# A change to a kernel

A Trainium2 kernel in Tile. Each change is traced through the code before it is run; then its result is given, and at the end why.

## The inputs

From the reference program:

~~~python
D_MODEL = 1024
BATCH = 1
SEQ = 256
DEPTH = 2
MEM_LEN = 256
D_RG = 1024
RG_BLOCKS = 4
RG_BLOCK = D_RG // RG_BLOCKS
RG_C = 8.0
CONV_W = 4
D_ML = 1024
ML_HEADS = 4
ML_HEAD_DIM = D_ML // ML_HEADS
ML_CHUNK = 128
D_XA = 1024
XA_HEADS = 4
XA_HEAD_DIM = D_XA // XA_HEADS
N_BRANCH = 3
N_IN = 2 * D_RG + 2 * D_ML + 2 * ML_HEADS + D_XA + N_BRANCH * D_MODEL
D_FF = 3584
N_EXPERTS = 8
TOP_K = 2
MOE_BLOCK = 128
N_DENSE = (DEPTH + 1) // 2
N_MOE = DEPTH // 2
EPS = 1e-6
GRID_W = 64
CTX_LEN = 256
HEAD_DIM = 64
ROPE_BASE = 10000.0
NORM_EPS = 1e-6
NEG_INF = -1e30
Q_BLOCK = 128
DIFF_HEADS = 4
DIFF_WIDTH = DIFF_HEADS * 2 * HEAD_DIM
NA_HEADS = 8
NA_WIDTH = NA_HEADS * HEAD_DIM
NA_MAX_ROWS = 8
NA_COLS = 16
AB_Q_COLS = DIFF_WIDTH + NA_WIDTH
AB_IN = 3 * DIFF_WIDTH + 3 * NA_WIDTH
AB_OUT = DIFF_WIDTH + NA_WIDTH
GQA_HEADS = 16
GQA_KV_HEADS = 4
GQA_GROUP = GQA_HEADS // GQA_KV_HEADS
SWA_WINDOW = 128
C_Q_COLS = GQA_HEADS * HEAD_DIM
C_KV_COLS = GQA_KV_HEADS * HEAD_DIM
def setup_inputs(seed=0):
    out = dict(first_inputs(seed))
    for name, value in second_inputs(seed + 1).items():
        if name != "x":
            out[name + "_2"] = value
    return out
def setup_inputs(seed=0):
    import zlib
    import numpy as np
    out = dict(_drawn_inputs(seed))
    spreads = {}
    factors = {'rg_b_a': 8.0,
     'rg_b_x': 4.862,
     'ml_b_i': 64.0,
     'mem_norm_g': 7.4,
     'norm_g_2': 8.0,
     'diff_lambda_2': 8.0,
     'diff_sub_g_2': 8.0,
     'na_rpb_2': 8.0,
     'attn_sinks_2': 8.0,
     'final_g_2': 32.132}
    for name, (base, spread) in spreads.items():
        noise = np.random.default_rng([zlib.crc32(name.encode()), seed]).standard_normal(out[name].shape)
        drawn = base * np.exp(spread * noise) if base else spread * noise
        out[name] = jnp.asarray(drawn.astype(out[name].dtype))
    for name, factor in factors.items():
        out[name] = (out[name] * factor).astype(out[name].dtype)
    return out
~~~

## The kernel

This version passes the check below. Parts that the changes do not touch are left out, as marked.

~~~python
import math
from contextlib import ExitStack
import numpy as np
import concourse.bass as bass
from concourse import mybir
F32 = mybir.dt.float32
F32R = mybir.dt.float32r
I32 = mybir.dt.int32
U32 = mybir.dt.uint32
AF = mybir.ActivationFunctionType
OP = mybir.AluOpType
AX = mybir.AxisListType
D = 1024
S = 256
KT = 8
EPS = 1e-6
NEG = -1e30
# ... lines 18 to 23 stand in the diff
        "norm_g_2", "diff_sub_g_2", "final_g_2"]
DIRECT = ["w_in", "rg_w_a", "rg_w_x", "ml_w_q", "ml_w_k", "ml_w_v", "ml_b_i", "ml_b_f", "w_kv", "w_br_rg",
          "w_br_ml", "w_br_xa", "w_out", "ffn_w1", "ffn_w3", "ffn_w2", "router_w", "router_b", "moe_w1",
          "moe_w3", "moe_w2", "c_2", "c_ctx_2", "w_in_ab_2", "w_out_ab_2", "diff_lambda_2", "na_rpb_2", "w_in_c_2",
          "w_out_c_2", "attn_sinks_2", "ffn_w1_2", "ffn_w3_2", "ffn_w2_2"]
def constants():
    p = np.arange(128)
    parts = {}
    parts["ident"] = np.eye(128)
# ... lines 33 to 40 left out
    late = {}
    first, parts = parts, late
    parts["slots"] = np.broadcast_to(np.arange(256), (128, 256))
# ... lines 44 to 67 left out
    at, tables = {}, []
    for group in (first, late):
# ... lines 70 to 73 left out
        tables.append(np.ascontiguousarray(np.concatenate(list(group.values()), axis=1).astype(np.float32)))
    return at, tables
class Kernel:
    def __init__(self, tc, A, shapes, out, const_at, stop=None):
        self.tc, self.nc, self.A, self.out, self.const_at, self.stop = tc, tc.nc, A, out, const_at, stop
# ... lines 79 to 83 left out
    def vec(self, name, *idx):
        off, shape = self.vec_at[name]
        lead = shape[:-1]
        per = shape[-1] // 128
        flat = 0
        for i, n in enumerate(lead):
            flat = flat * n + (idx[i] if i < len(idx) else 0)
        return self.vecs[:, off + flat * per: off + (flat + 1) * per]
    def const(self, name):
        off, n = self.const_at[name]
        return self.consts[:, off:off + n]
    def load(self, src, nk, n, k0=0, c0=0):
        raw = self.rawp.tile([128, 2048], F32, name="raw")
        v = raw[:, :nk * n].rearrange("p (k n) -> p k n", k=nk)
        self.nc.sync.dma_start(v, src[k0 * 128:(k0 + nk) * 128, c0:c0 + n].rearrange("(k p) n -> p k n", p=128))
        return v
    def split(self, view, a, b):
        nc = self.nc
        hi = self.hip.tile([128, a, b], F32R, name="hi", tag="hi")
        lo = self.lop.tile([128, a, b], F32R, name="lo", tag="lo")
        nc.scalar.copy(hi, view)
        nc.vector.tensor_sub(lo, view, hi.bitcast(F32))
        return hi, lo
    def bank(self, tag="a"):
        return self.psum.tile([128, 2, 256], F32, name="ps_" + tag, tag=tag)
    def big(self, name, dt=F32):
        return self.actp.tile([128, KT, S], dt, name=name, tag="big")
    def act_pair(self, name):
        return self.big(name + "h", F32R), self.big(name + "l", F32R)
    def proj(self, out, w, x, nk=KT, start=True, stop=True, skip=False):
# ... lines 114 to 116 left out
        for k in range(nk):
            for b in (xh, xl):
                nc.tensor.matmul(out, wh[:, k, :], b[:, k, :], start=start and n == 0, stop=False,
                                 skip_group_check=skip)
                n += 1
        for k in range(nk):
            nc.tensor.matmul(out, wl[:, k, :], xh[:, k, :], start=False, stop=stop and k == nk - 1,
                             skip_group_check=skip)
    def proj2(self, src, c0, x, tag="a"):
        ps = self.bank(tag)
        raw = self.load(src, KT, 256, c0=c0)
        for f in range(2):
            w = self.split(raw[:, :, f * 128:(f + 1) * 128], KT, 128)
            self.proj(ps[:, f, :], w, x)
        return ps
# ... lines 132 to 138 stand in the diff
        nc.vector.tensor_scalar(t[0].bitcast(I32), v.bitcast(I32), 1, None, op0=OP.arith_shift_right)
        nc.vector.tensor_scalar(t[0].bitcast(I32), t[0].bitcast(I32), -1, 0x5f3759df, op0=OP.mult, op1=OP.add)
        for _ in range(steps):
            nc.vector.tensor_mul(t[1], t[0], t[0])
            nc.vector.scalar_tensor_tensor(t[1], t[1], -0.5, v, op0=OP.mult, op1=OP.mult)
            nc.vector.scalar_tensor_tensor(t[0], t[1], 1.5, t[0], op0=OP.add, op1=OP.mult)
        return t[0]
    def spread(self, cols):
        nc = self.nc
        ps = self.bank("b")
        for t in range(2):
            dg = self.work.tile([128, 128], F32, name="diag", bufs=2)
            nc.vector.tensor_scalar(dg, self.ident, cols[:, t:t + 1], None, op0=OP.mult)
# ... lines 152 to 157 stand in the diff
            sq = self.pair("sq")
            nc.scalar.activation(sq, x[:, 2 * j:2 * j + 2, :], AF.Square)
            for i in range(2):
                for t in range(2):
                    nc.tensor.matmul(ps[:, 0, t:t + 1], sq[:, i, t * 128:(t + 1) * 128], self.ones[:, 0:1],
# ... lines 163 to 169 stand in the diff
        rstd = self.rms(x)
        rb = rstd[:, None, :].to_broadcast([128, 2, S])
        for j in range(4):
            xg = self.pair("xg")
            for i in range(2):
                f = 2 * j + i
                nc.vector.tensor_scalar(xg[:, i, :], x[:, f, :], g[:, f:f + 1], None, op0=OP.mult)
            nc.vector.tensor_mul(xg, xg, rb)
            s2 = slice(2 * j, 2 * j + 2)
            if shift is None:
                nc.scalar.copy(hi[:, s2, :], xg)
                nc.vector.tensor_sub(lo[:, s2, :], xg, hi[:, s2, :].bitcast(F32))
            else:
                for i in range(2):
                    f = 2 * j + i
                    nc.scalar.activation(hi[:, f, :], xg[:, i, :], AF.Identity, bias=shift[:, f:f + 1])
                    nc.vector.scalar_tensor_tensor(lo[:, f, :], xg[:, i, :], shift[:, f:f + 1],
                                                   hi[:, f, :].bitcast(F32), op0=OP.add, op1=OP.subtract)
        return hi, lo
    def log1p_exp_neg(self, out2, u, shape):
        nc = self.nc
        t = [self.row()[0:shape[0], 0:shape[1]] for i in range(3)]
        nc.vector.tensor_scalar(t[0], u, 2.0, None, op0=OP.add)
# ... lines 193 to 196 left out
        for k in (15, 13, 11, 9, 7, 5, 3):
            nc.vector.scalar_tensor_tensor(t[2], t[2], 1.0 / k, t[1], op0=OP.add, op1=OP.mult)
        nc.vector.scalar_tensor_tensor(out2, t[2], 1.0, t[0], op0=OP.add, op1=OP.mult)
    def setup(self):
        nc, A = self.nc, self.A
        self.vecs = self.persist.tile([128, self.n_vec], F32, name="vecs")
        self.consts = self.persist.tile([128, A["consts"].shape[1]], F32, name="consts")
        self.x = self.persist.tile([128, KT, S], F32, name="x")
# ... lines 205 to 207 left out
        self.ident, self.ones, self.eps = self.const("ident"), self.const("ones"), self.const("eps")
# ... lines 209 to 213 left out
    def tables(self):
# ... lines 215 to 226 left out
        nc.scalar.activation(t[0], t[0], AF.Exp, scale=-1.0)
        self.log1p_exp_neg(t[1], t[0], [128, 16])
        nc.vector.tensor_scalar(t[0], lam, -1.0, 0.0, op0=OP.mult, op1=OP.max)
        nc.vector.scalar_tensor_tensor(t[2], t[1], 2.0, t[0], op0=OP.mult, op1=OP.add)
# ... lines 231 to 234 left out
    def conv(self, pad, w, b, g, out):
        nc = self.nc
        for i in range(2):
            f = 2 * g + i
            nc.vector.tensor_scalar(out[:, i, :], pad[:, i, 3:3 + S], w(3)[:, f:f + 1], b[:, f:f + 1],
                                    op0=OP.mult, op1=OP.add)
            for k in range(3):
                nc.vector.scalar_tensor_tensor(out[:, i, :], pad[:, i, k:k + S], w(k)[:, f:f + 1], out[:, i, :],
                                               op0=OP.mult, op1=OP.add)
    def padded(self, ps):
        pad = self.b1.tile([128, 2, S + 4], F32, name="pad", bufs=2)
        self.nc.gpsimd.memset(pad[:, :, 0:3], 0.0)
        self.nc.scalar.copy(pad[:, :, 3:3 + S], ps)
        return pad
    def block_w(self, names, l, g):
        ts = []
        for n in names:
            t = self.b1.tile([128, 2, 256], F32, name="bd", bufs=4)
            self.nc.sync.dma_start(t, self.A[n][l, g].rearrange("(k p) n -> p k n", p=128))
            ts.append(t)
# ... lines 255 to 257 left out
        ps = self.bank()
# ... lines 259 to 263 left out
    def gate_rows(self, l, h):
        nc, W = self.nc, self.work
        raw = W.tile([128, KT, 8], F32, name="ifw", bufs=1)
        nc.sync.dma_start(raw, self.A["w_in"][l, :, 4096:4104].rearrange("(k p) n -> p k n", p=128))
        hi = W.tile([128, KT, 8], F32R, name="ifh", bufs=1)
        lo = W.tile([128, KT, 8], F32R, name="ifl", bufs=1)
        nc.scalar.copy(hi, raw)
        nc.vector.tensor_sub(lo, raw, hi.bitcast(F32))
        r = {n: self.row()[0:4, :] for n in ("i", "f", "u", "lp")}
        ps = self.bank("b")
        for j in range(2):
            self.proj(ps[0:4, j, :], (hi[:, :, 4 * j:4 * j + 4], lo[:, :, 4 * j:4 * j + 4]), h)
# ... lines 276 to 278 left out
        nc.scalar.activation(r["u"], r["u"], AF.Exp, scale=-1.0)
        self.log1p_exp_neg(r["lp"], r["u"], [4, S])
        nc.vector.tensor_scalar(r["f"], r["f"], 0.0, None, op0=OP.min)
        nc.vector.scalar_tensor_tensor(r["f"], r["lp"], -2.0, r["f"], op0=OP.mult, op1=OP.add)
        r.update({n: self.row()[0:4, :] for n in ("F", "a")})
        r.update({n: self.b1.tile([128, S], F32, name="row_" + n, bufs=1)[0:4, :] for n in ("M", "em")})
        ones = self.ones[0:4, :]
        nc.vector.tensor_tensor_scan(r["F"], ones, r["f"], 0.0, OP.mult, OP.add)
# ... lines 287 to 289 left out
        nc.vector.tensor_tensor_scan(r["M"], zero, r["a"], 0.0, OP.add, OP.max)
        nc.vector.tensor_add(r["F"], r["F"], r["M"])
        nc.scalar.activation(r["em"], r["F"], AF.Exp, scale=-1.0)
        pt = self.bank("b")
        for j in range(2):
            nc.tensor.transpose(pt[:, 0, 4 * j:4 * j + 4], r["a"][:, j * 128:(j + 1) * 128], self.ident[0:4, 0:4])
# ... lines 296 to 298 left out
    def tok2(self, src, c0, x):
        nc = self.nc
        ps = self.bank()
        raw = self.load(src, KT, 256, c0=c0)
        xh, xl = x
        ws = [self.split(raw[:, 4 * q:4 * q + 4, :], 4, 256) for q in range(2)]
        for t in range(2):
            ts = slice(t * 128, (t + 1) * 128)
# ... lines 307 to 323 left out
        ps = self.bank("b")
# ... lines 325 to 330 left out
        nc.vector.tensor_reduce(mx, ps, axis=AX.X, op=OP.max)
# ... lines 332 to 369 left out
        nc.scalar.activation(th, c, AF.Tanh, scale=0.5)
# ... lines 371 to 393 left out
        ps = self.bank("b")
# ... lines 395 to 451 left out
        py = self.proj2(w_in, 1024 + g * 256, h)
# ... lines 453 to 455 left out
        nc.scalar.activation(y2, y2, AF.Tanh, scale=math.sqrt(2.0 / math.pi) * 0.044715)
        nc.vector.scalar_tensor_tensor(ge, y2, 1.0, py, op0=OP.add, op1=OP.mult)
# ... lines 458 to 481 left out
    def rg_c(self, st, g, y):
        nc = self.nc
        ge, xc, tr, a = st[g]
        nc.scalar.activation(tr, tr, AF.Sqrt, scale=-1.0)
# ... lines 486 to 488 left out
        for j in range(2):
            nc.vector.tensor_tensor_scan(hs[:, j, :], a[:, j, :], xc[:, j, :], 0.0, OP.mult, OP.add)
        nc.vector.scalar_tensor_tensor(hs, hs, 0.25, ge, op0=OP.mult, op1=OP.mult)
        s2 = slice(2 * g, 2 * g + 2)
        nc.scalar.copy(y[0][:, s2, :], hs)
        nc.vector.tensor_sub(y[1][:, s2, :], hs, y[0][:, s2, :].bitcast(F32))
    def gate(self, st, l, b, h, j):
# ... lines 496 to 499 left out
        for q in range(2):
            f = l * 24 + b * 8 + 2 * j + q
            nc.scalar.activation(t[:, q, :], pg[:, q, :], AF.Tanh, scale=0.5, bias=hb[:, f:f + 1])
        st[j] = t
    def merge(self, st, l, b, y, merged, j):
# ... lines 505 to 507 left out
        s2 = slice(2 * j, 2 * j + 2)
        if b == 2:
            nc.vector.scalar_tensor_tensor(merged[:, s2, :], t, 1.0, pp, op0=OP.add, op1=OP.mult)
        else:
            nc.vector.scalar_tensor_tensor(t, t, 1.0, pp, op0=OP.add, op1=OP.mult)
            nc.vector.tensor_add(merged[:, s2, :], merged[:, s2, :], t)
    def memory(self, l):
        m = self.big("mem")
        self.nc.sync.dma_start(m, self.A["mem_t"].rearrange("(k p) t -> p k t", p=128))
        return self.norm(m, self.vec("mem_norm_g", l), "mn")
    def mixer(self, l, mn):
        nc = self.nc
        h = self.norm(self.x, self.vec("norm_mix_g", l), "h")
# ... lines 521 to 533 left out
        merged = self.big("merged")
        rows = self.bank("b")
        self.gate(G, l, 2, h, 0)
        self.xa_c(X, 3, yx)
        for g in range(4):
            if g < 3:
                self.ml_a(M, l, h, g + 1)
                self.gate(G, l, 2, h, g + 1)
# ... lines 542 to 549 left out
        for g in range(4):
            self.gate(G, l, 1, h, g)
# ... lines 552 to 559 left out
        for g in range(4):
            self.gate(G, l, 0, h, g)
# ... lines 562 to 565 left out
        for j in range(4):
            s2 = slice(2 * j, 2 * j + 2)
            nc.scalar.activation(m[0][:, s2, :], merged[:, s2, :], AF.Copy, scale=0.5)
            nc.vector.scalar_tensor_tensor(m[1][:, s2, :], merged[:, s2, :], 0.5, m[0][:, s2, :].bitcast(F32),
                                           op0=OP.mult, op1=OP.subtract)
        for j in range(4):
            self.add_x(0, j, self.proj2(self.A["w_out"][l], 256 * j, m))
    def ffn(self, hs, w1, w3, w2, ff, add, ada=0):
        nc, W = self.nc, self.work
# ... lines 575 to 578 left out
        def up(u):
            r1, r3 = self.load(w1, KT, 256, c0=u * 256), self.load(w3, KT, 256, c0=u * 256)
            ps = [(self.bank(), self.bank()) for _ in hs]
            for q, r in ((0, r1), (1, r3)):
                for f in range(2):
                    w = self.split(r[:, :, f * 128:(f + 1) * 128], KT, 128)
# ... lines 585 to 587 left out
            for s in range(len(hs)):
                p1, p3 = ps[s]
                t = self.pair("gt")
                nc.scalar.activation(t, p1, AF.Tanh, scale=0.5)
                nc.vector.scalar_tensor_tensor(t, t, 1.0, p1, op0=OP.add, op1=OP.mult)
                nc.vector.scalar_tensor_tensor(t, t, 0.5, p3, op0=OP.mult, op1=OP.mult)
                gh, gl = self.pair("gh", F32R), self.pair("gl", F32R)
                nc.scalar.copy(gh, t)
                nc.vector.tensor_sub(gl, t, gh.bitcast(F32))
                gs[u].append((gh, gl))
        def down(u):
            nonlocal accs
            r2 = self.load(w2, 2, D, k0=2 * u)
            ws = [self.split(r2[:, k:k + 1, :], 1, D) for k in range(2)]
            for s in range(len(hs)):
# ... lines 603 to 607 left out
                for k in range(2):
                    wh, wl = ws[k]
                    for f in range(8):
                        o = accs[f // 2][:, f % 2, :]
                        st = fresh and k == 0 and f % 2 == 0
                        fs = slice(f * 128, (f + 1) * 128)
                        nc.tensor.matmul(o, wh[:, 0, fs], gh[:, k, :], start=st, stop=False, skip_group_check=True)
                        nc.tensor.matmul(o, wh[:, 0, fs], gl[:, k, :], start=False, stop=False, skip_group_check=True)
                        nc.tensor.matmul(o, wl[:, 0, fs], gh[:, k, :], start=False, stop=(end and k == 1),
                                         skip_group_check=True)
                if end:
                    for j in range(4):
                        add(s, j, accs[j])
        for u in range(n + 1):
            if u < n:
                up(u)
            if u:
                down(u - 1)
            self.ada(ada)
# ... lines 627 to 652 stand in the diff
                nc.vector.tensor_scalar(one[i][:, t, :], lg[:, t, :], top[:, t, i:i + 1], None, op0=OP.is_equal)
                nc.vector.tensor_tensor_scan(cum[:, t, :], self.ones[:, 0:NE], one[i][:, t, :], 0.0, OP.mult, OP.add)
            nc.vector.scalar_tensor_tensor(one[i], cum, 1.0, one[i], op0=OP.is_equal, op1=OP.mult)
            if i == 0:
                nc.vector.tensor_scalar(cum, one[0], -1.0, 1.0, op0=OP.mult, op1=OP.add)
                nc.vector.tensor_mul(lg, lg, cum)
                nc.vector.scalar_tensor_tensor(lg, one[0], -3e38, lg, op0=OP.mult, op1=OP.add)
        ex = self.moep.tile([128, 2, 2], F32, name="ex", bufs=1)
        nc.vector.tensor_sub(ex[:, :, 1], top[:, :, 1], top[:, :, 0])
        nc.scalar.activation(ex[:, :, 1], ex[:, :, 1], AF.Exp)
        nc.vector.tensor_scalar(ex[:, :, 0], ex[:, :, 1], 1.0, None, op0=OP.add)
        nc.vector.reciprocal(ex[:, :, 0], ex[:, :, 0])
        nc.vector.tensor_mul(ex[:, :, 1], ex[:, :, 1], ex[:, :, 0])
        nc.vector.tensor_add(mask, one[0], one[1])
        for t in range(2):
            nc.vector.tensor_scalar(gate[:, t, :], one[0][:, t, :], ex[:, t, 0:1], None, op0=OP.mult)
            nc.vector.scalar_tensor_tensor(gate[:, t, :], one[1][:, t, :], ex[:, t, 1:2], gate[:, t, :],
                                           op0=OP.mult, op1=OP.add)
        pp = self.bank("b")
        nc.tensor.matmul(pp[:, 0, 0:NE], self.const("before"), mask[:, 0, :], start=True, stop=True)
        nc.tensor.matmul(pp[:, 0, NE:2 * NE], self.const("before"), mask[:, 1, :], start=False, stop=False,
                         skip_group_check=True)
        nc.tensor.matmul(pp[:, 0, NE:2 * NE], self.ones[:, :128], mask[:, 0, :], start=False, stop=True,
                         skip_group_check=True)
        nc.vector.tensor_copy(pos, pp[:, 0, 0:2 * NE].rearrange("p (t e) -> p t e", t=2))
        for t in range(2):
            nc.tensor.matmul(pp[:, 1, 0:NE], self.ones[:, :128], mask[:, t, :], start=False, stop=(t == 1),
                             skip_group_check=True)
        count = self.moep.tile([128, NE + 1], I32, name="count", bufs=1)
# ... lines 682 to 704 stand in the diff
        for t in range(2):
            for j in range(2):
                e = e0 + j
                nc.vector.tensor_scalar(oh[:, t, j * 128:(j + 1) * 128], self.slots[:, base:base + 128],
                                        pos[:, t, e:e + 1], mask[:, t, e:e + 1], op0=OP.is_equal, op1=OP.mult)
        xg = self.act_pair("xg")
        for q in range(4):
            ps = self.bank("b")
            for i in range(2):
                f = slice((2 * q + i) * 128, (2 * q + i + 1) * 128)
                for t in range(2):
                    for p in range(2):
                        nc.tensor.matmul(ps[:, i, :], ht[p][:, t, f], oh[:, t, :], start=(t + p == 0),
                                         stop=(t + p == 2))
            s2 = slice(2 * q, 2 * q + 2)
            nc.scalar.copy(xg[0][:, s2, :], ps)
            nc.vector.tensor_sub(xg[1][:, s2, :], ps, xg[0][:, s2, :].bitcast(F32))
        return xg
    def expert(self, e, xg, off, mask, gate, pos, base=0):
        nc, W = self.nc, self.work
        w1, w3, w2 = (self.A[n][0, e] for n in ("moe_w1", "moe_w3", "moe_w2"))
        xs = [x[:, :, off:off + 128] for x in xg]
        flat = lambda p: p.rearrange("p a b -> p (a b)")
        og = self.pair("og")
        for t in range(2):
            nc.vector.tensor_scalar(og[:, t, 0:128], self.slots[:, base:base + 128], pos[:, t, e:e + 1],
                                    gate[:, t, e:e + 1], op0=OP.is_equal, op1=OP.mult)
        pt = self.bank("b")
        for t in range(2):
            nc.tensor.transpose(pt[:, 0, t * 128:(t + 1) * 128], og[:, t, 0:128], self.ident)
        gt = self.moep.tile([128, S], F32, name="sct", bufs=2)
        nc.scalar.copy(gt, pt[:, 0, :])
        ys = [self.bank("b") for _ in range(2)]
        prev = None
        def down(c, g):
            for q in range(2):
                raw = self.load(w2, 2, D, k0=4 * c + 2 * q)
                for k in range(2):
                    wh, wl = self.split(raw[:, k:k + 1, :], 1, D)
                    kk = 2 * q + k
                    for n in range(2):
                        o, ns = flat(ys[n]), slice(n * 512, (n + 1) * 512)
                        nc.tensor.matmul(o, g[0][:, kk, :], wh[:, 0, ns], start=(c + kk == 0), stop=False)
                        nc.tensor.matmul(o, g[1][:, kk, :], wh[:, 0, ns], start=False, stop=False)
                        nc.tensor.matmul(o, g[0][:, kk, :], wl[:, 0, ns], start=False, stop=(c == 6 and kk == 3))
        for c in range(7):
            hs = []
# ... lines 752 to 758 stand in the diff
                            kk = 4 * q + 2 * p + k
                            nc.tensor.matmul(o, xs[0][:, kk, :], wh[:, k, :], start=(kk == 0), stop=False)
                            nc.tensor.matmul(o, xs[1][:, kk, :], wh[:, k, :], start=False, stop=False)
                            nc.tensor.matmul(o, xs[0][:, kk, :], wl[:, k, :], start=False, stop=(kk == 7))
                hs.append(o)
            t = flat(self.pair("mt"))
            nc.scalar.activation(t, hs[0], AF.Tanh, scale=0.5)
            nc.vector.scalar_tensor_tensor(t, t, 1.0, hs[0], op0=OP.add, op1=OP.mult)
            nc.vector.scalar_tensor_tensor(t, t, 0.5, hs[1], op0=OP.mult, op1=OP.mult)
# ... lines 768 to 774 stand in the diff
            if prev is not None:
                down(c - 1, prev)
            prev = g
        down(6, prev)
        y = self.moep.tile([128, D], F32, name="y", bufs=2)
        for n in range(2):
            nc.scalar.copy(y[:, n * 512:(n + 1) * 512], flat(ys[n]))
        for j in range(4):
            ps = self.bank("b")
            for i in range(2):
                f = 2 * j + i
                nc.tensor.matmul(ps[:, i, :], y[:, f * 128:(f + 1) * 128], gt, start=True, stop=True)
# ... lines 787 to 804 stand in the diff
        nc = self.nc
        self.silu = {}
        for n in ("c_2", "c_ctx_2"):
            c = self.A[n]
            t = self.adap.tile([128, D], F32, name="silu_" + n, bufs=1)
            nc.sync.dma_start(t, bass.AP(tensor=c.tensor, offset=c.offset, ap=[[0, 128], [1, D]]))
            for i in range(2):
                v = t[:, 512 * i:512 * i + 512]
                u = self.adap.tile([128, 512], F32, name="prod", bufs=2)
                nc.scalar.activation(u, v, AF.Tanh, scale=0.5)
                nc.vector.scalar_tensor_tensor(v, u, 1.0, v, op0=OP.add, op1=OP.mult)
# ... lines 816 to 819 left out
        self.mod_part = {k: self.persist.tile([128, 2, 48], F32, name="modp_%s%d" % k) for k in keys}
        self.later = LATER
        self.ada_left = [(l, c) for l in range(2) for c in range(48)]
    def ada(self, n=1):
        nc = self.nc
        for _ in range(n):
            if not self.ada_left:
                break
# ... lines 828 to 834 stand in the diff
                            continue
                        pr = self.adap.tile([128, 512], F32, name="prod", bufs=2)
                        nc.gpsimd.tensor_mul(pr, raw, s[:, 512 * q:512 * q + 512])
                        nc.scalar.activation(pr, pr, AF.Copy, accum_out=self.mod_part[name, l][:, q, c:c + 1])
    def ada_end(self):
        nc = self.nc
        for (name, l), m in self.mod.items():
            n = 16 if name == "c_ctx_2" and l == 1 else 48
            p = self.mod_part[name, l]
            nc.vector.tensor_add(m[:, :n], p[:, 0, :n], p[:, 1, :n])
            nc.vector.tensor_add(m[:, :n], m[:, :n], self.vec("ada_b_2", l)[:, :n])
    def mods(self, s, l, j):
        return self.mod["c_ctx_2" if s == 0 else "c_2", l][:, 8 * j:8 * j + 8]
    def modulated(self, s, l, i, name):
        g = self.sec.tile([128, 8], F32, name="gmod", bufs=4)
        self.nc.vector.scalar_tensor_tensor(g, self.mods(s, l, 3 * i + 1), 1.0, self.vec("norm_g_2", l, i),
                                            op0=OP.add, op1=OP.mult)
        return self.norm(self.streams[s], g, name, shift=self.mods(s, l, 3 * i))
    def add_mod(self, s, l, i, j, ps):
        m, x = self.mods(s, l, 3 * i + 2), self.streams[s]
        for q in range(2):
            f = 2 * j + q
            self.nc.vector.scalar_tensor_tensor(x[:, f, :], ps[:, q, :], m[:, f:f + 1], x[:, f, :], op0=OP.mult,
                                                op1=OP.add)
    def multi(self, src, c0, xs):
        pss = [self.bank() for _ in xs]
        raw = self.load(src, KT, 256, c0=c0)
        for f in range(2):
            w = self.split(raw[:, :, f * 128:(f + 1) * 128], KT, 128)
# ... lines 864 to 866 left out
    def multi_tok(self, src, c0, xs):
        nc = self.nc
        raw = self.load(src, KT, 256, c0=c0)
        ws = [self.split(raw[:, 4 * q:4 * q + 4, :], 4, 256) for q in range(2)]
        out = []
        for xh, xl in xs:
            ps = self.bank()
            for t in range(2):
                ts = slice(t * 128, (t + 1) * 128)
                for k in range(KT):
# ... lines 877 to 879 left out
                    nc.tensor.matmul(ps[:, t, :], xh[:, k, ts], wl[:, k % 4, :], start=False, stop=(k == KT - 1))
            out.append(ps)
# ... lines 882 to 884 left out
    def rope(self, ps):
        nc = self.nc
        t, m = self.half_pair("rt"), self.half_pair("rp")
        nc.scalar.copy(t, ps)
        pr = self.bank("b")[:, 0, :]
        nc.tensor.matmul(pr, self.late["rot"], t, start=True, stop=True)
        nc.vector.tensor_mul(m, pr, self.late["sin"])
        nc.vector.tensor_mul(t, t, self.late["cos"])
        nc.vector.tensor_add(t, t, m)
        return t
    def half_pair(self, name):
        return self.sec.tile([128, S], F32, name=name, tag="half", bufs=3)
    def q_stack(self, src, out):
        nc = self.nc
        for b in range(2):
            a, o = slice(64 * b, 64 * b + 64), slice(64 - 64 * b, 128 - 64 * b)
            nc.scalar.copy(out[a, b, :], src[a, :])
            nc.vector.tensor_sub(out[o, b, :], src[a, :], out[a, b, :].bitcast(F32))
    def k_stack(self, src, out):
        nc = self.nc
        for b in range(2):
            a, o = slice(64 * b, 64 * b + 64), slice(64 - 64 * b, 128 - 64 * b)
            nc.scalar.copy(out[a, 0, b, :], src[a, :])
            nc.scalar.copy(out[o, 0, b, :], src[a, :])
            nc.vector.tensor_sub(out[a, 1, b, :], src[a, :], out[a, 0, b, :].bitcast(F32))
            nc.vector.tensor_sub(out[o, 1, b, :], src[a, :], out[a, 0, b, :].bitcast(F32))
    def v_stack(self, ps):
# ... lines 912 to 914 left out
        nc.scalar.copy(v[:, :, :, 0, :], src)
        nc.vector.tensor_sub(v[:, :, :, 1, :], src, v[:, :, :, 0, :].bitcast(F32))
        return v
    def score(self, out, q, b, t, k, first):
        for part in range(2):
            self.nc.tensor.matmul(out, q[:, b, t * 128:(t + 1) * 128], k[:, part, b, :], start=first and part == 0,
                                  stop=part == 1, skip_group_check=True)
    def attend(self, q, b, ks, vs, hv, put, more=None, sink=None):
# ... lines 923 to 925 left out
        def weigh():
# ... lines 927 to 950 left out
            for t in range(2):
                nc.scalar.activation(dst[t], srcs[t], AF.Exp, scale=0.125, bias=mx[:, t:t + 1],
# ... lines 953 to 959 left out
        def turn():
            st["pT"] = []
            for n in range(nk):
                pt = self.bank("b")
                for t in range(2):
                    for kk in range(2):
                        src = st["p"][t]
                        src = src[:, kk * 128:(kk + 1) * 128] if nk == 1 else src[:, n, kk * 128:(kk + 1) * 128]
                        nc.tensor.transpose(pt[:, kk, t * 128:(t + 1) * 128], src, self.ident)
                hi, lo = self.pair("pTh", F32R), self.pair("pTl", F32R)
                nc.scalar.copy(hi, pt)
                nc.vector.tensor_sub(lo, pt, hi.bitcast(F32))
                st["pT"].append((hi, lo))
        def gather():
            put(hv, lambda out, first: product(out, first))
        def product(out, first):
            n = 0
            for (hi, lo), v in zip(st["pT"], vs):
                for kk in range(2):
                    w = v[:, kk, hv].rearrange("p a d -> p (a d)")
                    for x in (hi, lo):
                        n += 1
                        nc.tensor.matmul(out, w, x[:, kk, :], start=first and n == 1, stop=n == 4 * nk,
                                         skip_group_check=True)
# ... lines 984 to 1001 left out
    def diff(self, s, q, ks, vs, f, dst):
# ... lines 1003 to 1005 left out
        def job(t):
# ... lines 1007 to 1041 left out
            def gather():
                if t == 0:
                    both["po"] = self.bank()
                po = both["po"]
                for kt in range(2 * nk):
                    nc.tensor.matmul(po[:, 0, t * 128:(t + 1) * 128], st["pT"][:, kt * 128:(kt + 1) * 128],
                                     vs[kt // 2][:, kt % 2, f * 128:(f + 1) * 128], start=(t + kt == 0),
                                     stop=(kt == 2 * nk - 1), skip_group_check=True)
                if t == 0:
                    return
                o, ss = self.half_pair("ot"), self.own("ss", 2)
                for i in range(2):
                    c = slice(i * 128, (i + 1) * 128)
                    nc.scalar.activation(o[:, c], po[:, 0, c], AF.Square, accum_out=ss[:, i:i + 1])
                nc.vector.tensor_scalar(ss, ss, 1.0 / 128, EPS, op0=OP.mult, op1=OP.add)
                r = self.rsqrt(ss, [128, 2])
                for i in range(2):
                    c = slice(i * 128, (i + 1) * 128)
                    nc.vector.tensor_scalar(o[:, c], po[:, 0, c], r[:, i:i + 1], None, op0=OP.mult)
                both["o"] = o
# ... lines 1062 to 1072 left out
        queue, live = [], []
# ... lines 1074 to 1094 left out
    def split_act(self, x, name):
        nc = self.nc
        hi, lo = self.act_pair(name)
# ... lines 1098 to 1117 left out
    def second_setup(self):
        nc, A = self.nc, self.A
        skip = self.const_at["slots"][1]
        tab = self.sec.tile([128, A["late"].shape[1] - skip], F32, name="late", bufs=1)
        nc.sync.dma_start(tab, A["late"][:, skip:])
        self.late = {n: tab[:, self.const_at[n][0] - skip:self.const_at[n][0] - skip + self.const_at[n][1]]
                     for n in ("cos", "sin", "rot", "flip", "namask", "swa")}
# ... lines 1125 to 1128 left out
        lt = self.sec.tile([128, 4, 64], F32, name="lam4", bufs=1)
# ... lines 1130 to 1147 left out
    def mixer_ab(self):
        nc, A = self.nc, self.A
# ... lines 1150 to 1153 left out
        def dense(kind, u, f):
            q0, k0, v0 = (256 * u + (0, 512)[kind], 256 * u + (1024, 2048)[kind], 256 * u + (1536, 2560)[kind])
# ... lines 1156 to 1179 left out
            def values():
                vals[kind, u] = []
                for ps in self.multi_tok(w, v0, hs):
                    if kind == 0:
                        v = self.att.tile([128, 2, 256], F32, name="vd", tag="vs", bufs=3)
                        nc.scalar.copy(v, ps)
                    else:
                        v = self.v_stack(ps)
                    vals[kind, u].append(v)
            for s in range(2):
                steps.append(lambda s=s: keys(s))
            for s in range(2):
                steps.append(lambda s=s: queries(s))
            if f == 0:
                steps.append(values)
            return steps
        def jobs(kind, u, f):
# ... lines 1197 to 1200 left out
            for s in range(2):
# ... lines 1202 to 1207 left out
                for b in range(2):
                    def more(ps, t, b=b):
                        nc.tensor.matmul(ps[:, 1, :], self.late["flip"], bias[:, t, b].rearrange("p i c -> p (i c)"),
                                         start=False, stop=True, skip_group_check=True)
                    out.append(self.attend(Q[g][s], b, ks, vs, 2 * f + b, put, more if s else None))
# ... lines 1213 to 1219 left out
    def mixer_c(self):
        nc, A = self.nc, self.A
        hs = [self.modulated(s, 1, 0, f"h{s}") for s in range(2)]
        w = A["w_in_c_2"][0]
        oT = self.big("o")
        swa = self.late["swa"].rearrange("p (a b) -> p a b", a=2)
        K, V, Q, raws = {}, [], {}, {}
        def keys(P, s):
            if s == 0:
                if P == 0:
                    raws["k"] = self.load(w, KT, 256, c0=1024)
                raws["kw"] = self.split(raws["k"][:, :, P * 128:(P + 1) * 128], KT, 128)
# ... lines 1232 to 1234 left out
            k = self.att.tile([128, 2, 2, S], F32R, name="ks", tag="ks", bufs=4)
            self.k_stack(self.rope(ps) if s else ps, k)
            K[P].append(k)
        def values():
            V.extend(self.v_stack(ps) for ps in self.multi_tok(w, 1280, hs))
        def queries(P, g):
            if g == 0:
                raws["q"] = [self.load(w, KT, 256, c0=512 * P + 256 * i) for i in range(2)]
            hi = self.hip.tile([128, KT, 128], F32R, name="hi", tag="hi")
            lo = self.lop.tile([128, KT, 128], F32R, name="lo", tag="lo")
            for i in range(2):
                src = raws["q"][i][:, :, 64 * g:64 * g + 64]
                c = slice(64 * i, 64 * i + 64)
                nc.scalar.copy(hi[:, :, c], src)
                nc.vector.tensor_sub(lo[:, :, c], src, hi[:, :, c].bitcast(F32))
            ps = self.bank()[:, 0, :]
            self.proj(ps, (hi, lo), hs[1])
            q = self.att.tile([128, 2, S], F32R, name="qc", tag="qc", bufs=8)
            self.q_stack(self.rope(ps), q)
            Q[P, g] = q
        def more(ps, t):
            c = slice(128 * (1 - t), 128 * (2 - t))
            nc.tensor.matmul(ps[:, 1, c], self.ident, swa[:, t, :], start=False, stop=True, skip_group_check=True)
        def jobs(P):
            out = []
            for i in range(2):
                for g in range(4):
# ... lines 1262 to 1265 left out
                    out.append(self.attend(Q[P, g], i, K[P], V, 2 * P + i, put, more, sink))
            return out
        step = lambda fn, *a: lambda: fn(*a)
        first = [step(keys, 0, s) for s in range(2)] + [step(queries, 0, g) for g in range(4)] + [values]
        second = [step(keys, 1, s) for s in range(2)] + [step(queries, 1, g) for g in range(4)]
        self.weave([(first, lambda: jobs(0)), (second, lambda: jobs(1))])
# ... lines 1272 to 1274 left out
    def second(self):
        tc, A = self.tc, self.A
        with ExitStack() as c1:
            self.sec = c1.enter_context(tc.tile_pool(name="sec", bufs=2))
            self.rawp = c1.enter_context(tc.tile_pool(name="rawp2", bufs=3))
            self.actp = c1.enter_context(tc.tile_pool(name="actp2", bufs=6))
            self.second_setup()
            with tc.tile_pool(name="att0", bufs=4) as self.att:
# ... lines 1283 to 1290 left out
            with tc.tile_pool(name="att1", bufs=4) as self.att:
# ... lines 1292 to 1303 left out
    def run(self):
        tc, A = self.tc, self.A
        with ExitStack() as ctx:
            pool = lambda name, bufs, **kw: ctx.enter_context(tc.tile_pool(name=name, bufs=bufs, **kw))
            self.persist = pool("persist", 1)
            self.hip = pool("hip", 4)
            self.lop = pool("lop", 4)
            self.work = pool("work", 2)
            self.psum = ctx.enter_context(tc.tile_pool(name="psum", bufs=4, space=bass.MemoryType.PSUM))
            self.phases()
            self.nc.sync.dma_start(self.out.rearrange("(k p) t -> p k t", p=128), self.x)
    def phases(self):
        self.setup()
        self.first()
# ... lines 1318 to 1329 stand in the diff
        self.renorm(self.vec("final_norm_g"))
        if self.stop == "b2x":
            return
        self.second()
        if not self.stop:
            self.renorm(self.vec("final_g_2"))
    def first(self):
        tc, A = self.tc, self.A
        with ExitStack() as c1:
            self.rawp = c1.enter_context(tc.tile_pool(name="rawp", bufs=4))
            self.actp = c1.enter_context(tc.tile_pool(name="actp", bufs=7))
            self.b1 = c1.enter_context(tc.tile_pool(name="b1", bufs=2))
            self.adap = c1.enter_context(tc.tile_pool(name="adap", bufs=2))
            self.tables()
            self.ada_setup()
            for l in range(2):
# ... lines 1346 to 1348 left out
                if l == 0:
                    h = self.norm(self.x, self.vec("norm_ffn_g", 0), "h")
# ... lines 1351 to 1355 left out
def arrays_of(inputs):
# ... lines 1357 to 1363 left out
    const_at, (arrays["consts"], arrays["late"]) = constants()
    return arrays, const_at
def build(nc, arrays, shapes, const_at, stop=None):
    import concourse.tile as tile
    A = {n: nc.dram_tensor(f"in_{n}_dram", a.shape, mybir.dt.from_np(a.dtype), kind="ExternalInput").ap()
         for n, a in arrays.items()}
    out = nc.dram_tensor("out_0_dram", (D, S), F32, kind="ExternalOutput").ap()
    with tile.TileContext(nc, schedule_with_timeline_sim=True) as tc:
        Kernel(tc, A, shapes, out, const_at, stop).run()
def kernel(**inputs):
# ... lines 1374 to 1376 left out
    arrays, const_at = arrays_of(inputs)
    build(nc, arrays, {n: np.asarray(inputs[n]).shape for n in VECS}, const_at)
    r = run_bass_kernel_spmd(nc, [{f"in_{n}_dram": a for n, a in arrays.items()}], core_ids=[0])
    return np.ascontiguousarray(r.results[0]["out_0_dram"].T)[None]
~~~

## The check

Each version is built for the chip and then run in the instruction-level simulator with its race detector on. The run must end, and the outputs must be finite and agree with the reference within bounds. A version can fail by a data race, a semaphore race, a deadlock, NaN or inf, wrong values, a read of memory that it has not written, or a refusal by the build. The simulator fills memory that was never written with NaN and refuses most reads of bytes that still belong to an earlier tile. Tile gives a tile its slot at its first write; tiles of one tag take their slots in the order in which the code first writes them, while other ready work may be reordered; a deadlock over slots is found when the kernel is built.

## Change 1, to the kernel above

~~~diff
--- before.py
+++ after.py
@@ -18,6 +18,7 @@
 D_FF = 3584
 HID = 2816
 NE = 8
+AHEAD = 6
 LATER = 100
 VECS = ["norm_mix_g", "conv_rg_w", "conv_rg_b", "rg_b_a", "rg_b_x", "rg_lambda", "conv_ml_w", "conv_ml_b",
         "ml_norm_g", "mem_norm_g", "b_merge", "norm_ffn_g", "final_norm_g", "ada_b_2",
@@ -132,7 +133,7 @@
     def row(self):
         return self.b1.tile([128, S], F32, name="r1", bufs=7)
     def pair(self, name, dt=F32):
-        return self.work.tile([128, 2, S], dt, name=name, tag="w2", bufs=12)
+        return self.work.tile([128, 2, S], dt, name=name, tag="w2", bufs=11)
     def rsqrt(self, v, shape, steps=3):
         nc = self.nc
         t = [self.work.tile([128, 8], F32, name=f"rq{i}", bufs=2)[0:shape[0], 0:shape[1]] for i in range(2)]
@@ -152,6 +153,8 @@
             nc.tensor.matmul(ps[:, 0, t * 128:(t + 1) * 128], self.ones[:, :128], dg, start=True, stop=True)
         return ps
     def rms(self, x):
+        return self.spread(self.rms_cols(x))[:, 0, :]
+    def rms_cols(self, x):
         nc = self.nc
         ps = self.bank("b")
         for j in range(4):
@@ -163,7 +166,7 @@
                                      start=(j + i + t == 0), stop=(j + i == 4), skip_group_check=True)
         ms = self.work.tile([128, 2], F32, name="ms", bufs=2)
         nc.vector.tensor_scalar(ms, ps[:, 0, 0:2], 1.0 / D, EPS, op0=OP.mult, op1=OP.add)
-        return self.spread(self.rsqrt(ms, [128, 2]))[:, 0, :]
+        return self.rsqrt(ms, [128, 2])
     def norm(self, x, g, name, shift=None):
         nc = self.nc
         hi, lo = self.act_pair(name)
@@ -627,26 +630,23 @@
     def add_x(self, s, j, ps):
         s2 = slice(2 * j, 2 * j + 2)
         self.nc.vector.tensor_add(self.x[:, s2, :], self.x[:, s2, :], ps)
-    def route(self, h):
+    def route(self, xg, r):
         nc, W = self.nc, self.work
-        rw = self.moep.tile([128, KT, NE], F32, name="rw", bufs=1)
-        nc.sync.dma_start(rw, self.A["router_w"][0].rearrange("(k p) e -> p k e", p=128))
-        rb = self.moep.tile([128, NE], F32, name="rb", bufs=1)
-        b = self.A["router_b"]
-        nc.sync.dma_start(rb, bass.AP(tensor=b.tensor, offset=b.offset, ap=[[0, 128], [1, NE]]))
+        rw, rb = self.rw, self.rb
         ps = self.bank("b")
-        for t in range(2):
-            for k in range(KT):
-                for i in range(2):
-                    nc.tensor.matmul(ps[:, 0, t * NE:(t + 1) * NE],
-                                     h[i][:, k, t * 128:(t + 1) * 128].bitcast(F32), rw[:, k, :],
-                                     start=(t + k + i == 0), stop=(k == KT - 1 and i == 1), skip_group_check=True)
+        for k in range(KT):
+            nc.tensor.matmul(ps[0:NE, 0, :], rw[:, k, :], xg[:, k, :], start=(k == 0), stop=(k == KT - 1))
+        lt = self.moep.tile([NE, S], F32, name="lt", bufs=1)
+        nc.scalar.copy(lt, ps[0:NE, 0, :])
+        for t in range(2):
+            nc.tensor.transpose(ps[:, 1, t * NE:(t + 1) * NE], lt[:, t * 128:(t + 1) * 128], self.ident[0:NE, 0:NE])
         small = lambda n: self.moep.tile([128, 2, NE], F32, name=n, bufs=1)
         lg, cum, mask, gate, pos = (small(n) for n in ("lg", "cum", "mask", "gate", "pos"))
         one = [small(f"one{i}") for i in range(2)]
         top = self.moep.tile([128, 2, 2], F32, name="top", bufs=1)
-        nc.vector.tensor_add(lg, ps[:, 0, 0:2 * NE].rearrange("p (t e) -> p t e", t=2),
-                             rb[:, None, :].to_broadcast([128, 2, NE]))
+        for t in range(2):
+            nc.vector.scalar_tensor_tensor(lg[:, t, :], ps[:, 1, t * NE:(t + 1) * NE], r[:, t:t + 1], rb,
+                                           op0=OP.mult, op1=OP.add)
         for i in range(2):
             for t in range(2):
                 nc.vector.tensor_reduce(top[:, t, i:i + 1], lg[:, t, :], axis=AX.X, op=OP.max)
@@ -682,23 +682,20 @@
         nc.vector.tensor_copy(count[:, 0:NE], pp[:, 1, 0:NE])
         nc.vector.tensor_reduce(count[:, NE:NE + 1], pp[:, 1, 0:NE], axis=AX.X, op=OP.max)
         return mask, gate, pos, count
-    def by_token(self, h):
-        nc = self.nc
-        out = []
-        for i in range(2):
-            o = self.actp.tile([128, 2, D], F32R, name=f"ht{i}", tag="big")
-            for t in range(2):
-                for q in range(2):
-                    ps = self.bank("b").rearrange("p a b -> p (a b)")
-                    for f in range(4):
-                        nc.tensor.transpose(ps[:, f * 128:(f + 1) * 128],
-                                            h[i][:, 4 * q + f, t * 128:(t + 1) * 128].bitcast(F32), self.ident)
-                    if i == 0:
-                        nc.scalar.copy(o[:, t, q * 512:(q + 1) * 512], ps)
-                    else:
-                        nc.vector.tensor_copy(o[:, t, q * 512:(q + 1) * 512], ps)
-            out.append(o)
-        return out
+    def by_token(self, xg, r):
+        nc = self.nc
+        hi, lo = (self.actp.tile([128, 2, D], F32R, name=f"ht{i}", tag="big") for i in range(2))
+        for t in range(2):
+            for q in range(2):
+                ps = self.bank("b").rearrange("p a b -> p (a b)")
+                for f in range(4):
+                    nc.tensor.transpose(ps[:, f * 128:(f + 1) * 128], xg[:, 4 * q + f, t * 128:(t + 1) * 128],
+                                        self.ident)
+                c = slice(q * 512, (q + 1) * 512)
+                nc.scalar.activation(hi[:, t, c], ps, AF.Copy, scale=r[:, t:t + 1])
+                nc.vector.scalar_tensor_tensor(lo[:, t, c], ps, r[:, t:t + 1], hi[:, t, c].bitcast(F32), op0=OP.mult,
+                                               op1=OP.subtract)
+        return hi, lo
     def gather(self, ht, mask, pos, e0, base=0):
         nc = self.nc
         oh = self.pair("oh", F32R)
@@ -752,7 +749,7 @@
             for w in (w1, w3):
                 o = flat(self.bank())
                 for q in range(2):
-                    raw = self.load(w, 4, 512, k0=4 * q, c0=512 * c)
+                    raw = self.ready.pop(0) if self.ready else self.load(w, 4, 512, k0=4 * q, c0=512 * c)
                     for p in range(2):
                         wh, wl = self.split(raw[:, 2 * p:2 * p + 2, :], 2, 512)
                         for k in range(2):
@@ -768,7 +765,7 @@
             pt = flat(self.bank("b"))
             for j in range(4):
                 nc.tensor.transpose(pt[:, j * 128:(j + 1) * 128], t[:, j * 128:(j + 1) * 128], self.ident)
-            g = [self.work.tile([128, 4, 128], F32R, name=n, tag="w2", bufs=12) for n in ("mgh", "mgl")]
+            g = [self.work.tile([128, 4, 128], F32R, name=n, tag="w2", bufs=11) for n in ("mgh", "mgl")]
             pv = pt.rearrange("p (a b) -> p a b", a=4)
             nc.scalar.copy(g[0], pv)
             nc.vector.tensor_sub(g[1], pv, g[0].bitcast(F32))
@@ -787,18 +784,40 @@
             self.add_x(0, j, ps)
     def moe(self):
         nc, tc = self.nc, self.tc
-        h = self.norm(self.x, self.vec("norm_ffn_g", 1), "h")
-        mask, gate, pos, count = self.route(h)
-        ht = self.by_token(h)
+        self.rw = self.moep.tile([128, KT, NE], F32, name="rw", bufs=1)
+        nc.sync.dma_start(self.rw, self.A["router_w"][0].rearrange("(k p) e -> p k e", p=128))
+        self.rb = self.moep.tile([128, NE], F32, name="rb", bufs=1)
+        b = self.A["router_b"]
+        nc.sync.dma_start(self.rb, bass.AP(tensor=b.tensor, offset=b.offset, ap=[[0, 128], [1, NE]]))
+        self.slots = self.moep.tile([128, 256], F32, name="slots", bufs=1)
+        o, n = self.const_at["slots"]
+        nc.sync.dma_start(self.slots, self.A["late"][:, o:o + n])
+        self.ready = []
+        for c in range(2):
+            for n in ("moe_w1", "moe_w3"):
+                for q in range(2):
+                    if len(self.ready) < AHEAD:
+                        self.ready.append(self.load(self.A[n][0, 0], 4, 512, k0=4 * q, c0=512 * c))
+        xg = self.big("xg")
+        g = self.vec("norm_ffn_g", 1)
+        for f in range(8):
+            nc.vector.tensor_scalar(xg[:, f, :], self.x[:, f, :], g[:, f:f + 1], None, op0=OP.mult)
+        r = self.rms_cols(self.x)
+        mask, gate, pos, count = self.route(xg, r)
+        ht = self.by_token(xg, r)
+        first = self.gather(ht, mask, pos, 0)
         most = nc.values_load(count[0:1, NE:NE + 1], min_val=0, max_val=S)
+        rawp, ready, self.ready = self.rawp, self.ready, []
         with tc.If(most > 128):
+            self.rawp = self.rawo
             for e in range(NE):
                 n = nc.values_load(count[0:1, e:e + 1], min_val=0, max_val=S)
                 with tc.If(n > 128):
                     xg = self.gather(ht, mask, pos, e - e % 2, 128)
                     self.expert(e, xg, 128 * (e % 2), mask, gate, pos, 128)
+        self.rawp, self.ready = rawp, ready
         for e in range(0, NE, 2):
-            xg = self.gather(ht, mask, pos, e)
+            xg = self.gather(ht, mask, pos, e) if e else first
             for j in range(2):
                 self.expert(e + j, xg, 128 * j, mask, gate, pos)
     def ada_setup(self):
@@ -828,7 +847,7 @@
             l, c = self.ada_left.pop(0)
             with self.tc.high_priority(offset=-self.later):
                 for q in range(2):
-                    raw = self.adap.tile([128, 512], F32, name="adaw", bufs=2)
+                    raw = self.adap.tile([128, 512], F32, name="adaw", bufs=3)
                     nc.sync.dma_start(raw, self.A["ada_t"][l, 128 * c:128 * c + 128, 512 * q:512 * q + 512])
                     for name, s in self.silu.items():
                         if name == "c_ctx_2" and l == 1 and c >= 16:
@@ -1318,12 +1337,10 @@
         if self.stop in ("mix0", "ffn0", "mix1"):
             return
         with ExitStack() as c1:
-            self.rawp = c1.enter_context(self.tc.tile_pool(name="rawp1", bufs=8))
+            self.rawp = c1.enter_context(self.tc.tile_pool(name="rawp1", bufs=7))
+            self.rawo = c1.enter_context(self.tc.tile_pool(name="rawo", bufs=2))
             self.actp = c1.enter_context(self.tc.tile_pool(name="actp1", bufs=6))
             self.moep = c1.enter_context(self.tc.tile_pool(name="moep", bufs=2))
-            self.slots = self.moep.tile([128, 256], F32, name="slots", bufs=1)
-            o, n = self.const_at["slots"]
-            self.nc.sync.dma_start(self.slots, self.A["late"][:, o:o + n])
             self.moe()
         if self.stop == "ffn1":
             return
~~~

### Trace

1. The diff, in order.
   - `AHEAD = 6` is new.
   - Tag `w2` goes from 12 to 11 slots, in `pair` and in the expert's `g`.
   - `rms` is split into `rms_cols`, which returns the [128, 2] columns, plus `spread`.
   - `route` takes `xg, r`. It multiplies with `rw` stationary into `ps[0:NE, 0, :]`, copies to `lt`, transposes into `ps[:, 1, ...]`, and scales by `r`.
   - `by_token` transposes raw `xg` and scales by `r` during evacuation.
   - `expert` pops `self.ready` before it loads.
   - `moe` moves the `rw`, `rb` and `slots` loads, preloads six raws, gathers the first pair before the `If`, and switches `rawp` to `rawo` inside the `If`.
   - `adaw` goes from 2 to 3 slots.
   - `rawp1` goes from 8 to 7, and `rawo` is new with 2.

2. `rms_cols`. The old return was `self.spread(self.rsqrt(ms, [128, 2]))[:, 0, :]`. The new `rms` gives `self.spread(self.rms_cols(x))[:, 0, :]`, the same value. Column t of the result holds 1/rms for tokens 128t to 128t+127, one per partition. The result lives in `rq0`, which has 2 slots. Could a later `rsqrt` take its slot while `route` and `by_token` read it? Neither calls `rsqrt`, and Tile's release depends on all accessors. Closed.

3. Logits. Each `matmul(ps[0:NE, 0, :], rw[:, k, :], xg[:, k, :])` has K=128, M=8, N=256, with both operands F32. The output is 1 KiB in a 2 KiB bank.
   - k=0 starts the group, k=3 adds, and k=7 stops it. The result [e, token] is the sum over features of w·g·x.
   - `lt` is [8, 256] and is written whole by `nc.scalar.copy` before it is read.
   - The transpose of `lt[:, 0:128]` takes identity [8, 8] and fills `ps[:, 1, 0:8]`; t=1 fills columns 8 to 15.
   - Does the transpose's flag clearing harm row 0? The Trainium skill's PSUM page says clearing touches bits, not data. The group is already complete, and t=1 adds to nothing. Harmless.
   - The bank is written by TensorE while ScalarE may still read it, but the transposes read `lt`, which that copy produces. The dependency puts the read first.

4. Scaling. `scalar_tensor_tensor(lg[:, t, :], ps[:, 1, t*8:(t+1)*8], r[:, t:t+1], rb, mult, add)` has one tensor input in PSUM and one in SBUF, with an SBUF pointer scalar starting at partition 0. That is legal for VectorE. The bias is added after the scale, so logits equal (x·g·r)·w + b, as before. All 16 columns of `lg` are written, and 16 columns of the bank are read. The F32 `xg` is no less precise than the former hi+lo pair.

5. `by_token`. For t=1, q=1, f=3, the source is `xg[:, 7, 128:256]` and the output is columns 384 to 511. Each bank's partitions are now tokens, so `r[:, t:t+1]` is the right per-partition factor.
   - `activation(hi[:, t, c], ps, AF.Copy, scale=r[:, t:t+1])`: is a pointer scale legal? The ScalarE page says scale may be an immediate or a [128, 1] pointer operand. The bias is left to its default. Copy has special operand handling in the back end that the page does not detail, so a small doubt stays.
   - `lo` = ps·r − hi, written as F32R. ScalarE and VectorE read the same bank; `lo` needs `hi`, so they are ordered. The t and q loops cover all 1024 columns of both halves. Values are right.

6. Tag `big`, 6 slots of 8 KiB. First writes run: `xg` 1, `ht0` 2, `ht1` 3, first pair 4 and 5. Inside the `If`, the e=0 pair takes slot 6 and then the slot of the norm's `xg`, whose last reader is `by_token`, ahead of the `If`. For e=1 the e=0 pair is released after its expert. Live at that point are `ht` 2, `first` 2 and the current pair 2, which is 6. After the `If`, experts 0 and 1 use `first`. e=2 gathers into two free slots, and at e=6 the same holds. No cycle. The Python rebinding of `xg` inside the `If` does not touch `first`.

7. Raw slots. `self.ready` is filled in the order c=0 w1 q0,q1, w3 q0,q1, then c=1 w1 q0,q1: six. `expert(0)` loops c, then (w1, w3), then q, so pops match in tensor, `k0` and `c0`. c=1 w3 finds the list empty and loads.
   - `down(0, prev)` runs after c=1's loads, and uses `self.load`, never the list.
   - Six slots are held over the `If` and one of the seven is free.
   - Would the overflow experts pop expert 0's weights? `self.ready` is `[]` there, restored afterwards.
   - Would they wait for a raw slot held by later code? They use `rawo`. Each raw there is split before the next is needed, so 2 slots suffice.
   Had `rawp` been kept, one free slot would still have cycled. Closed either way.

8. `rw`, `rb` and `slots` are each DMA-written before `route` and `gather` read them. `self.slots` is still set before `expert`. The DMA for `slots` uses `o, n`; `n` is later rebound only after use.

9. `w2` at 11. Could a holder of 12 exist? In the two-stream `ffn`, `gs[u-1]` holds 4, `gs[u]` reaches 4 and `t` adds 1: 9. In `expert`: `prev` 2, new `g` 2, `mt` 1, perhaps `og` and `oh`: at most 7. In `norm`: 1 or 2. For `attend`, `pT` with two blocks holds 4, plus whatever the omitted score lines hold. The mixer's gate and branch states are in omitted lines, so their peak cannot be formed; nothing printed reaches 12.

10. Space.
   - First phase: `adaw` adds 512·4 = 2048 bytes and `w2` loses 2·256·4 = 2048, net zero.
   - MoE phase: raws go from 8 to 9 slots, +8192 bytes; `lt` adds 1024; `w2` gives back 2048; net +7168.
   - Large terms now: raws 72 KiB, `big` 48, hi and lo 32, `w2` 22, `x` 8, `y` 8, making 190 KiB. `sct` 2, `slots` 1, `lt` 1 and `diag` 1 bring 195 KiB, plus small tiles, vectors and constants.
   The limit is about 208 KiB. Constant widths are in omitted lines, so the exact total cannot be formed; the printed parts leave about 13 KiB for them.

11. `adaw` at 3 slots only deepens the ring: each raw is read by `gpsimd.tensor_mul` and released.

12. Weighing. No printed line yields a fault. The risks left are the unseen peak of `w2`, the MoE space total, and a pointer scale with Copy. The riskiest new access is six preloaded raws held across a conditional; `rawp, ready, self.ready = self.rawp, self.ready, []` with `self.rawp = self.rawo` closes it. The forecast is a pass.

Verdict before the run: it passes the check (chance of passing: 80 in 100).

### Result

The version deadlocked.

~~~text
DeadlockException: Deadlock detected!
Tile raw_22200 (needed by I-22201, InstDMACopy from kernel.py::99) is waiting for a slot of tag 'raw' (without tag= or offset=, a tile's tag is its name) of pool 'rawp1' (bufs=7); all of that tag's slots are held by raw_12821, raw_12823, raw_12825, raw_12827, raw_12829, raw_12831, raw_22178.
Tile xgh_13059 (needed by I-13038, BassTileConditionalBlock from kernel.py::811) is waiting for a slot of tag 'big' of pool 'actp1' (bufs=6); only 4 of that tag's slots are held (by ht0_12943, ht1_12944, xgh_12978, xgl_12979), but this control-flow block can't start until as many are free as its body uses.
If the tiles on a line above must be live at the same time, raise bufs= for their tag or give some of them another tag.
  line 1395, in kernel: build(nc, arrays, {n: np.asarray(inputs[n]).shape for n in VECS}, const_at)
  line 1388, in build: with tile.TileContext(nc, schedule_with_timeline_sim=True) as tc:
~~~

## Trying a fix

The `big` line is the root. `I-13038` is the outer `If` block. Of the six slots in `actp1`, four are held: `ht0`, `ht1` and the pair `xgh_12978`, `xgl_12979` from `first = self.gather(ht, mask, pos, 0)`. Two are free, and the block, gathering a pair per overflow expert, needs more at its start. `first` is read only by experts 0 and 1, behind the block, and their first writes in tags that the body also uses, such as `hi` and `w2`, must follow the body's, so neither can move. Step 6 let slots turn over inside the block and missed this start condition. The `raw` line follows: `rawp1` holds six preloads plus `raw_22178`, whose readers sit behind the block; its body uses `rawo`, so `rawp1` does not gate it. A repair can leave four `big` slots free, as in the passing version. So the first pair must be gathered after the `If`.

~~~diff
--- before.py
+++ after.py
@@ -806,5 +806,4 @@
         mask, gate, pos, count = self.route(xg, r)
         ht = self.by_token(xg, r)
-        first = self.gather(ht, mask, pos, 0)
         most = nc.values_load(count[0:1, NE:NE + 1], min_val=0, max_val=S)
         rawp, ready, self.ready = self.rawp, self.ready, []
@@ -818,5 +817,5 @@
         self.rawp, self.ready = rawp, ready
         for e in range(0, NE, 2):
-            xg = self.gather(ht, mask, pos, e) if e else first
+            xg = self.gather(ht, mask, pos, e)
             for j in range(2):
                 self.expert(e + j, xg, 128 * j, mask, gate, pos)
~~~

With the early pair gone, only `ht0` and `ht1` stay held across the block; the raw `xg` ends with `by_token`. Four `big` slots are free, the count with which the earlier version passed. The preloads, `rawo` and the new routing stay, and no tile is added. What could still show is the unseen space total, 11 slots of `w2`, or wrong values from the scale on Copy. A pass is likely. Chance of passing: 84 in 100.

The patched version passed the check.

The run confirms that four free `big` slots suffice and that the six preloads may cross the `If`; it was not made on a chip. The patch cures the fault and gives up the early gather. "must be gathered after the `If`" is too strong. The source could run experts 0 and 1 before the `If`, so that `first` is released ahead of it; in that sense "neither can move" is too strong as well. No run tried that. The body's exact need stays unprinted.

## Why change 1 failed

The rule that decides is in the message: "this control-flow block can't start until as many are free as its body uses". It fits the way Tile schedules an `If`, as one unit.

Before the change only the `ht` pair crossed the block, because `h` had its last reader in `by_token`. That left four slots, and the patched version leaves four again.

On a chip. The build stops while the instructions are being ordered, so no program exists and nothing reaches a chip.

The trace in hindsight. Step 6 went wrong. It counted "`ht` 2, `first` 2 and the current pair 2, which is 6" and closed with "No cycle". That assumed that the block may start and then be handed its slots pair by pair. Since everything in an `If` is scheduled as one unit, the whole body's need should have been set against the two slots left beside `ht` and `first`.

Step 7's remark that with `rawp` kept one free slot "would still have cycled" rests on the same false assumption as step 6, that the block may start without its start condition being met. It is therefore unsupported, and no run kept `rawp` inside the block beside the six preloads. Its use of `rawo` holds in the patched version.

Step 12's "No printed line yields a fault" was false: the early `gather` ahead of the printed `If` does. The step named the preloaded raws as the riskiest access. The patched version keeps them and passes, so alone they do not deadlock. The other doubts in step 12, the `w2` peak, the space and the pointer scale with Copy, were also no fault for the check: the patched version has all three, and it built and ran.

To carry over. When a tile is written before a Tile `If` and read in it, or after it by work that cannot be reordered ahead of it, count it as held when the block starts, and check the slots left in its tag against the block's start condition, not just against one iteration's live tiles.
